# A change to a kernel

A Trainium2 kernel in raw Bass. Each change is traced through the code before it is run; then its result is given, and at the end why.

## The inputs

From the reference program:

~~~python
D_MODEL = 1024
BATCH = 1
SEQ = 2048
DEPTH = 1
CHUNK = 64
WINDOW = 128
WINDOW_CHUNKS = WINDOW // CHUNK
N_Q_HEADS = 8
N_KV_HEADS = 2
Q_PER_KV = N_Q_HEADS // N_KV_HEADS
HEAD_DIM = 64
ATTN_WIDTH = N_Q_HEADS * HEAD_DIM
KV_WIDTH = N_KV_HEADS * HEAD_DIM
SSM_WIDTH = D_MODEL // 2
SSM_GROUP = 16
SSM_GROUPS = SSM_WIDTH // SSM_GROUP
SSM_STATE = 64
DT_MIN = 1e-3
DT_MAX = 1e-1
N_BRANCHES = 2
IN_WIDTH = ATTN_WIDTH + 2 * KV_WIDTH + SSM_WIDTH + N_BRANCHES * D_MODEL
D_FF = 2816
CONV_WIDTH = 3
REL_BUCKETS = 32
REL_MAX_DIST = 128
RMS_EPS = 1e-6
NEG_INF = -1e30
kernel_name = "hybrid_swa_sink_s5_convffn_block"
~~~

The reference program's inputs, by name, type and shape:

~~~text
x: float32 [1, 2048, 1024]
w_in: float32 [1, 1024, 3328]
attn_sinks: float32 [1, 8]
w_attn_branch: float32 [1, 512, 1024]
lam_re: float32 [1, 32, 64]
lam_im: float32 [1, 32, 64]
log_dt: float32 [1, 32]
ssm_b_re: float32 [1, 32, 64, 16]
ssm_b_im: float32 [1, 32, 64, 16]
ssm_c_re: float32 [1, 32, 16, 64]
ssm_c_im: float32 [1, 32, 16, 64]
ssm_d: float32 [1, 512]
w_glu: float32 [1, 512, 512]
b_glu: float32 [1, 512]
w_ssm_branch: float32 [1, 512, 1024]
w_out: float32 [1, 1024, 1024]
rel_bias: float32 [32, 8]
norm_mix: float32 [1, 1024]
norm_ffn: float32 [1, 1024]
w_up: float32 [1, 1024, 5632]
conv_w: float32 [1, 3, 5632]
conv_b: float32 [1, 5632]
w_down: float32 [1, 2816, 1024]
norm_final: float32 [1024]
~~~

## The kernel

This version passes the check below. Parts that the changes do not touch are left out, as marked.

~~~python
from contextlib import ExitStack
import numpy as np
import concourse.bass as bass
from concourse import mybir
F32 = mybir.dt.float32
F32R = mybir.dt.float32r
I32 = mybir.dt.int32
BF16 = mybir.dt.bfloat16
ALU = mybir.AluOpType
ACT = mybir.ActivationFunctionType
AX = mybir.AxisListType
P = 128
SEQ, D = 2048, 1024
# ... lines 14 to 30 left out
N_IN, N_GATE, N_GLU, N_AB, N_OUT = 10, 2 * KD, 2, KD, KD
# ... lines 32 to 36 left out
U_OUT = U_AB + N_AB
U_FFN = U_OUT + N_OUT
U_TABLES = 12
U_UP = U_FFN
U_DN = U_UP + 2 * FT
PASSES = 2
ITEMS = PASSES * FT
UNITS = U_FFN + ITEMS
# ... lines 45 to 61 left out
def build(nc, A):
    with ExitStack() as ctx:
# ... lines 64 to 70 left out
        def wait(eng, s, v):
            if not isinstance(v, int) or v > 0:
# ... lines 73 to 124 left out
        wd = [(at(f"wd_hi{i}", a, [D], F32R), at(f"wd_lo{i}", a + 4, [D], F32R)) for i, a in enumerate((96, 104, 128, 136))]
# ... lines 126 to 129 left out
        w_raw = [at(f"w_raw{i}", 176 + 4 * i, [D]) for i in range(2)]
# ... lines 131 to 163 left out
        raw_in = [sem(f"raw_loaded{i}") for i in range(2)]
        raw_free = [sem(f"raw_free{i}") for i in range(2)]
        hi_made = sem("w_hi_made")
        w_ready = sem("w_ready")
# ... lines 168 to 267 left out
        apart = sem("pool_waits_apart")
# ... lines 269 to 336 left out
        def f(ap):
            return ap.bitcast(F32)
# ... lines 339 to 377 left out
        def _(sp):
            def load(n, b, unit):
                wait(sp, raw_free[b], n)
                src = A["wu"][bass.ds(unit, 1)].rearrange("u p n -> (u p) n")
                sp.dma_start(w_raw[b][:, :], src).then_inc(raw_in[b], 16)
# ... lines 383 to 406 left out
            def load_down(blk, i, c, k0):
                sp.wait_ge(raw_free[c % 2], i * 2 + (blk * (UNITS // 2) + U_FFN // 2 + c // 2))
                src = A["wu"][bass.ds(i * 4 + (U_DN + c - k0), 1)].rearrange("u p n -> (u p) n")
                sp.dma_start(w_raw[c % 2][:, :], src).then_inc(raw_in[c % 2], 16)
            def load_ff(blk, i, c, p):
                if not isinstance(i, int) or c >= 4:
# ... lines 413 to 415 left out
            def ffn_traffic(blk):
                x2 = A["x2"].rearrange("(n p) d -> p n d", p=P)
                for b in range(2):
                    sp.wait_ge(raw_free[b], blk * (UNITS // 2) + U_FFN // 2)
# ... lines 420 to 426 left out
                def period(i, c):
                    sp.wait_ge(*item(slot_ready, W22, blk, i, c))
                    load_pair(i, c + 2)
                    if not isinstance(i, int) or c:
# ... lines 431 to 446 left out
                store_ff(blk, 0, FT - 2)
                load_down(blk, 0, 2, 0)
                load_down(blk, 0, 3, 0)
                for k in range(4, 8):
                    load_down(blk, 0, k, 0)
                    load_ff(blk, 0, k, 0)
                    if k == 5:
                        store_ff(blk, 0, FT - 1)
                    if k == 7:
                        for b in range(2):
                            sp.wait_ge(ff_st[b], 16 * (blk + 1) * (FT // 2))
                        sp.wait_ge(x2_st, 16 * TT * (blk + 1))
                        for j in range(4):
                            sp.dma_start(xres[:, 2 * j:2 * j + 2, :], x2[:, 2 * j:2 * j + 2, :]).then_inc(x2_in[j], 16)
                        if blk + 1 < BLOCKS:
                            load_x(sp, blk + 1)
                with sp.Fori(2, 5) as i:
                    for c in range(4):
                        load_down(blk, i, c, 0)
                        load_ff(blk, i, c, 0)
                for k in range(20, 24):
                    load_down(blk, 0, k, FT * (k // FT))
                    load_ff(blk, 0, k, k // FT)
                with sp.Fori(6, 11) as i:
                    for c in range(4):
                        load_down(blk, i, c, FT)
                        load_ff(blk, i, c, 1)
            for blk in range(BLOCKS):
                if blk == 0:
                    sp.wait_ge(s5_in, 16 * N_S5_IN)
                    sp.wait_ge(set_in, 16 * N_SET_IN)
                    load_x(sp, 0)
                    load(0, 0, 0)
                    load(0, 1, 1)
                    sp.wait_ge(set_dve, 1)
                    sp.dma_start(A["tables"][:, :, TB_T:TB_V].rearrange("g p n -> p g n"),
                                 bc(zeros[:, :].unsqueeze(1), [P, PAIRS, 256])).then_inc(set_zero, 16)
                    for g in range(2):
                        rows = slice(SS * g, SS * g + SS)
                        for ri in range(2):
                            lo = TB_V + ri * 256 + (1 - g) * P
                            sp.dma_start(A["tables"][:, rows, lo:lo + P].rearrange("g p n -> p g n"),
                                         bc(zeros[rows, 0:P].unsqueeze(1), [SS, PAIRS, P])).then_inc(set_zero, 16)
                    for n in range(2, U_TABLES + 2):
                        load(n // 2, n % 2, n)
                        if n == U_TABLES - 1:
                            store_state_output()
                    store_first_order()
                first = U_TABLES // 2 + 1 if blk == 0 else 0
                with sp.Fori(first, U_FFN // 2) as i:
                    for b in range(2):
                        load(i + blk * (UNITS // 2), b, i * 2 + b)
                ffn_traffic(blk)
            sp.wait_ge(set_zero, 16 * 5)
            sp.wait_ge(bias_st, 16)
            sp.wait_ge(v_st, 16 * 4)
            sp.wait_ge(set_out, 16 * N_SET_OUT)
            sp.wait_ge(out_st, 16 * TT * BLOCKS)
        @block.gpsimd
        def _(pool):
            order = Order(chain_p)
            nc.gpsimd.memset(kprev[:, :], 0.0).then_inc(chain_p, 1)
            nc.gpsimd.memset(vprev[:, :], 0.0).then_inc(chain_p, 1)
            nc.gpsimd.memset(carry[:, :, :], 0.0).then_inc(chain_p, 1)
            def split(n_slot, n_all, b, hi, lo):
                pool.wait_ge(raw_in[b], n_slot * 16 + 16)
                pool.sem_inc(apart, 1)
                nc.gpsimd.tensor_copy(hi, w_raw[b][:, :]).then_inc(hi_made, 1)
                pool.wait_ge(hi_made, n_all + 1)
                nc.gpsimd.tensor_tensor(lo, w_raw[b][:, :], f(hi), ALU.subtract).then_inc(w_ready, 1)
                pool.wait_ge(w_ready, n_all + 1)
                pool.sem_inc(raw_free[b], 1)
            def ring(n_ring, n_slot, n_all, b):
                wait(pool, s_used, n_ring - 1)
                split(n_slot, n_all, b, w_hi[b][:, :, :].rearrange("p k n -> p (k n)"),
                      w_lo[b][:, :, :].rearrange("p k n -> p (k n)"))
            for blk in range(BLOCKS):
                u0, r0, h0 = blk * UNITS, blk * U_OUT, blk * UNITS // 2
                if blk == 0:
                    for b in range(2):
                        ring(0, 0, b, b)
                else:
                    pool.wait_ge(*item(prod_done, W22, blk - 1, 0, FT - 1))
                with pool.Fori(1 if blk == 0 else 0, U_OUT // 2) as i:
                    for b in range(2):
                        ring(i * 2 + (r0 + b), i + h0, i * 2 + (u0 + b), b)
                for k in range(N_OUT):
                    u = U_OUT + k
                    if k == 0:
                        pool.wait_ge(ybr_ready, (blk + 1) * 8)
                    if k == 4:
                        pool.wait_ge(s_used, r0 + U_OUT)
                    split(h0 + u // 2, u0 + u, u % 2, wo[k][0][:, :], wo[k][1][:, :])
                def half(j, i, c):
                    val, gate = pair_raw[c % 2]
                    small = sum_first if isinstance(i, int) and c == 0 else sums
                    src = {W11: val[:, 0:HK, :], W12: val[:, HK:, :], S1: small[0][:, :, :], S2: small[1][:, :, :],
                           S3: gate[:, 0:HK, :], S4: val[:, HK:, :], W22: gate[:, HK:, :]}[j]
                    if j in (W11, W12, W22):
                        pool.wait_ge(pair_in[c % 2], i * 32 + 32 * (blk * (FT // 2) + c // 2 + 1))
                    else:
                        pool.wait_ge(sum_made, i * 8 + (4 * (blk * FT + c) + j - S1 + 1))
                    if not isinstance(i, int) or c:
                        pool.wait_ge(*item(prod_done, j, blk, i, c - 1))
                    pool.sem_inc(apart, 1)
                    nc.gpsimd.tensor_copy(slot_hi[j][:, :, :], src).then_inc(slot_half[KIND[j]], 1)
                pool.wait_ge(s_used, r0 + U_OUT)
                for j in (W11, W12, S1, S2):
                    half(j, 0, 0)
                pool.wait_ge(o_done, (blk + 1) * TT)
                for j in (S3, S4, W22):
                    half(j, 0, 0)
                half(W11, 0, 1)
                half(W12, 0, 1)
                def period(i, c):
                    here = isinstance(i, int)
                    if not here or c:
                        half(W22, i, c)
                    if not here or c + 1 < FT:
                        half(S1, i, c + 1)
                        half(S2, i, c + 1)
                    if not here or c + 2 < FT:
                        half(W11, i, c + 2)
                        half(W12, i, c + 2)
                    if not here or c + 1 < FT:
                        half(S3, i, c + 1)
                        half(S4, i, c + 1)
                period(0, 0)
                period(0, 1)
                with pool.Fori(1, FT // 2 - 1) as i:
                    period(i, 0)
                    period(i, 1)
                period(0, FT - 2)
                period(0, FT - 1)
                def down_item(i, c):
                    if not isinstance(i, int):
                        pool.wait_ge(d_used, i * 4 + (blk * ITEMS + c - 3))
                    elif c == 0:
# ... lines 585 to 591 stand in the diff
                    for c in range(4):
                        down_item(i, c)
        @block.scalar
        def _(act):
            order = Order(chain_a)
            def copy(out, in_, s=None, n=1, **kw):
                ins = nc.scalar.activation(out, in_, kw.pop("func", ACT.Identity), **kw)
                if s is not None:
                    ins.then_inc(s, n)
                return ins
            s5_loads = [(lamr[:, :], A["lam_re"]), (lami[:, :], A["lam_im"]), (ldt[:, :], A["log_dt"]),
                        (bre[:, :, :], A["b_re"]), (bim[:, :, :], A["b_im"]), (cre[:, :, :], A["c_re"]), (cim[:, :, :], A["c_im"])]
            loads = [(ident[:, :], A["eye"]), (onehot[0:32, :], A["onehot"]), (relb[0:32, :], A["rel_bias"]),
                     (dskip[0:SC, :, :], A["ssm_d"]), (gain[:, :], A["norm_mix"]),
                     (bglu[:, :], A["b_glu"]), (convp[:, :, :, :], A["conv"]), (sink[:, 0, 0, :], A["sinks"][:, 0:2]),
                     (sink[:, 0, 1, :], A["sinks"][:, 0:2]), (sink[:, 1, 0, :], A["sinks"][:, 2:4]),
                     (sink[:, 1, 1, :], A["sinks"][:, 2:4])]
            for o, i in s5_loads:
                act.dma_start(o, i).then_inc(s5_in, 16)
            for o, i in loads:
                act.dma_start(o, i).then_inc(set_in, 16)
            assert len(s5_loads) == N_S5_IN and len(loads) == N_SET_IN
            act.wait_ge(set_pe, 1)
            copy(natb[0:QH, :], ps[0:QH, 3, 0:NREL], set_evac, 1)
            act.wait_ge(set_evac, 1)
            act.dma_start(A["bias_scr"], bc(natb[0:QH, :].unsqueeze(1), [QH, CH, NREL])).then_inc(bias_st, 16)
            act.wait_ge(set_dve, 2)
            copy(sm["sn"][:, :], sm["r"][:, :], func=ACT.Sin)
            copy(sm["sh"][:, :], sm["half"][:, :], set_act, 1, func=ACT.Sin)
            def load_bias(blk):
                heads = A["bias_scr"].rearrange("(g h) q r -> h g (q r)", h=2)
                act.wait_ge(bias_st, 16)
                act.wait_ge(set_zero, 16 * 5)
                for hp in range(2):
                    src = heads[hp][:, CH - 1:CH - 1 + CH * (NREL - 1)].rearrange("g (q r) -> q g r", q=CH)
                    rows = slice(CH * hp, CH * hp + CH)
                    act.dma_start(bias[rows, 2, :, :], src[:, :, 0:2 * CH]).then_inc(bias_in, 16)
                    act.dma_start(bias[rows, 1, :, 0:CH], src[:, :, CH:2 * CH]).then_inc(bias_in, 16)
                    act.dma_start(bias[rows, 1, :, CH:], src[:, :, 0:CH]).then_inc(bias_in, 16)
                    if blk == 0:
                        act.dma_start(bias[rows, 0, :, 0:CH], src[:, :, CH:2 * CH]).then_inc(bias_in, 16)
            def store_phases():
                act.wait_ge(set_dve, 3)
                act.dma_start(A["tables"][:, :, TB_C:TB_T].rearrange("g p n -> p g n"),
                              tcs[:, :, :, :].rearrange("p a b n -> p a (b n)")).then_inc(set_out, 16)
            def state_input():
                act.wait_ge(set_out, 16)
                for j in range(8):
                    act.wait_ge(set_pe, 1 + j + 1)
                    copy(wt[:, 2 * j:2 * j + 2].rearrange("p a b n -> p (a b n)"), ps[:, 2 + j % 4, :], set_evac, 1)
                act.wait_ge(set_evac, 9)
                act.dma_start(A["tables"][:, :, TB_W:TB_C].rearrange("g p n -> p g n"),
                              wt[:, :, :, :].rearrange("p a b n -> p a (b n)")).then_inc(set_out, 16)
            def first_order():
                for j in range(4):
                    act.wait_ge(set_pe, 9 + j + 1)
                    for g in range(2):
                        copy(kmat[0:SC, 4 * j:4 * j + 4, g, :], ps[0:SC, 4 + 2 * (j % 2) + g, :].rearrange("p (a n) -> p a n", a=4),
                             set_evac if g else None)
            def square(src, stat, i, sq, count):
                wait(act, sq, count - 1)
                nc.scalar.activation(junk[i % 2][:, :].bitcast(BF16), src, ACT.Square,
                                     accum_out=stat["ssq"][:, i:i + 1]).then_inc(sq, 1)
            def root(stat, var, std, count, lo, hi):
                act.wait_ge(var, count)
                copy(stat["std"][:, lo:hi], stat["var"][:, lo:hi], std, 1, func=ACT.Sqrt)
            def transposed_hi(blk, h):
                for n in range(8 * h, 8 * h + 8):
                    k = n % 8
                    act.wait_ge(tr_done, blk * 16 + n + 1)
                    copy(act_hi[:, k, h * HALF:(h + 1) * HALF], ps[:, 4 + n % 4, :], hi_done, 1, scale=gain[:, k:k + 1])
            def x_squares(blk, h):
                for i in range(4 * h, 4 * h + 4):
                    act.wait_ge(x_in[i // 2], 16 * (blk + 1))
                    square(x_half(blk, h)[:, i % 4, :], stat_x, i, sq_x, blk * TT + i)
            def x_root(blk, h):
                root(stat_x, var_x, std_x, 2 * blk + h + 1, 4 * h, 4 * h + 4)
            def out_square(blk, i):
                act.wait_ge(dn_evac, blk * TT + i + 1)
                square(xres[:, i, :], stat_o, i, sq_o, blk * TT + i)
# ... lines 672 to 674 left out
            for blk in range(BLOCKS):
# ... lines 676 to 866 left out
                def first_partial(i, c):
                    act.wait_ge(*item(prod_done, W11, blk, i, c))
                    if not isinstance(i, int) or c:
                        act.wait_ge(c11_out, at_pair(i, c, 0))
                    copy(part1[:, :], ps[:, banks(c)[0], :], part_out, 1)
                def second_partial(i, c):
                    act.wait_ge(*item(prod_done, S2, blk, i, c))
                    if not isinstance(i, int) or c:
                        act.wait_ge(c12_out, at_pair(i, c, 0))
                    copy(part2[:, :], ps[:, banks(c)[0], :], part_out, 1)
                def fifth_partial(i, c):
                    act.wait_ge(*item(prod_done, S1, blk, i, c))
                    if not isinstance(i, int) or c:
                        act.wait_ge(c22_out, at_pair(i, c, 0))
                    copy(part5[:, :], ps[:, banks(c)[2], :], part_out, 1)
                def conv_row(i, c):
                    if not isinstance(i, int) or c >= 2:
# ... lines 884 to 894 left out
                def gate_out_pair(i, c):
# ... lines 896 to 902 left out
                    act.sem_inc(apart_a, 1)
                    edge(i, c, 1)
                    centre(c, 1, z[:, HALF:], pre[1][:, 2 + HALF:]).then_inc(z_made, 1)
                def value_out_pair(i, c):
                    act.wait_ge(c12_out, at_pair(i, c))
                    if not isinstance(i, int) or c >= 2:
                        act.wait_ge(ff_st[c % 2], i * 16 + 16 * (blk * (FT // 2) + c // 2))
                    act.sem_inc(apart_a, 1)
# ... lines 911 to 917 left out
                def down_hi(i, c):
                    act.wait_ge(ffr_in[c % 4], i * 16 + 16 * (blk * (ITEMS // 4) + c // 4 + 1))
                    if not isinstance(i, int) or c >= 4:
# ... lines 921 to 939 left out
                def period(i, c):
                    here = isinstance(i, int)
# ... lines 942 to 993 left out
        def _(dve):
# ... lines 995 to 1016 left out
            def norm_scale(stat, lo, hi, sq, sq_count, var, std, part):
# ... lines 1018 to 1022 left out
                dve.sem_inc(var, 1)
# ... lines 1024 to 1029 left out
            def transposed_lo(blk, h):
                for n in range(8 * h, 8 * h + 8):
# ... lines 1032 to 1034 left out
                    stt(act_lo[:, k, cols], ps[:, 4 + n % 4, :], gain[:, k:k + 1], f(act_hi[:, k, cols]),
                        ALU.mult, ALU.subtract).then_inc(act_ready, 1)
# ... lines 1037 to 1078 left out
            def cmul(outr, outi, ar, ai, br_, bi_, t1, t2, conj=False, negate=False):
                link(tt(t1, ar, br_, ALU.mult))
                link(tt(t2, ai, bi_, ALU.mult))
                link(tt(outr, t1, t2, ALU.add if conj else ALU.subtract))
                link(tt(t1, ar, bi_, ALU.mult))
                link(tt(t2, ai, br_, ALU.mult))
                if negate:
                    link(stt(outi, t1, -1.0, t2, ALU.mult, ALU.subtract))
                else:
                    link(tt(outi, t1, t2, ALU.subtract if conj else ALU.add))
# ... lines 1089 to 1113 left out
            dve.sem_inc(set_dve, 1)
# ... lines 1115 to 1134 left out
            dve.sem_inc(set_dve, 1)
# ... lines 1136 to 1138 left out
            dve.sem_inc(set_dve, 1)
# ... lines 1140 to 1144 left out
            for blk in range(BLOCKS):
# ... lines 1146 to 1153 left out
                for i in range(TT + 2):
                    if i < TT:
# ... lines 1156 to 1169 left out
                        tt(dif[b][:, :], sk, mx8[b][:, :], ALU.subtract).then_inc(max_ready, 1)
# ... lines 1171 to 1178 left out
                    if i >= 2:
# ... lines 1180 to 1182 left out
                        tt(attn_lo[:, :, cols].rearrange("p j (a q) -> p j a q", a=2),
                           ps[:, 2 + m % 2, :].rearrange("p (a j q) -> p j a q", a=2, j=4),
                           f(attn_hi[:, :, cols]).rearrange("p j (a q) -> p j a q", a=2), ALU.subtract).then_inc(attn_ready, 1)
# ... lines 1186 to 1190 left out
                for n in range(PAIRS + 1):
# ... lines 1192 to 1216 left out
                    if n < PAIRS:
                        dve.wait_ge(sin_read, blk * PAIRS + n + 1)
                        tt(s_rot[b][:, 0, :], s_tmp[b][:, 0, :], s_tmp2[b][:, 1, :], ALU.add)
                        order.mark(tt(s_rot[b][:, 1, :], s_tmp[b][:, 1, :], s_tmp2[b][:, 0, :], ALU.subtract))
                        rot_at[n] = order.n
                    if last >= 0:
# ... lines 1223 to 1227 left out
                        tt(h[:, 0, 1:NCH + 1], t1[:, 0, :], t2[:, 1, :], ALU.subtract)
# ... lines 1229 to 1234 left out
                for n in range(8):
# ... lines 1236 to 1238 left out
                    tt(yT_lo[:, kt, :].rearrange("p (n t) -> p t n", t=STEP)[sel], ps[:, 2 + n % 6, :].rearrange("p (t n) -> p t n", t=4),
                       f(yT_hi[:, kt, :]).rearrange("p (n t) -> p t n", t=STEP)[sel], ALU.subtract).then_inc(y_ready, 1)
                dve.wait_ge(y_ready, (blk + 1) * 8)
                for n in range(9):
# ... lines 1243 to 1249 left out
                    if n >= 1:
# ... lines 1251 to 1253 left out
                        tt(ybr_lo[:, m, cols], glu_y[b][:, :], f(ybr_hi[:, m, cols]), ALU.subtract).then_inc(ybr_ready, 1)
                for m in range(KD):
# ... lines 1256 to 1266 left out
                    tt(act_lo[:, m, :], ga[:, :], f(act_hi[:, m, :]), ALU.subtract).then_inc(act_ready, 1)
# ... lines 1268 to 1275 left out
                def later(i, c):
                    return not isinstance(i, int) or c > 0 or blk > 0
                def weight_sum(j, i, c):
                    val, gate = pair_raw[c % 2]
                    a11, a12, a21, a22 = val[:, 0:HK, :], val[:, HK:, :], gate[:, 0:HK, :], gate[:, HK:, :]
                    first, second = sum_first if isinstance(i, int) and c == 0 else sums
# ... lines 1282 to 1286 left out
                        tt(first[:, :, :], a21, a22, ALU.add).then_inc(sum_made, 1)
                    elif j == S2:
                        dve.wait_ge(sum_made, made + 1)
                        if later(i, c):
                            dve.wait_ge(*item(slot_ready, S2, blk, i, c - 1))
                        tt(second[:, :, :], first[:, :, :], a11, ALU.subtract).then_inc(sum_made, 1)
                    elif j == S3:
                        tt(a21, a11, a21, ALU.subtract).then_inc(sum_made, 1)
                    else:
                        dve.wait_ge(sum_made, made + 2)
                        dve.wait_ge(*item(slot_ready, W12, blk, i, c))
                        tt(a12, a12, second[:, :, :], ALU.subtract).then_inc(sum_made, 1)
                def slot_low(j, i, c):
                    val, gate = pair_raw[c % 2]
                    small = sum_first if isinstance(i, int) and c == 0 else sums
                    src = {W11: val[:, 0:HK, :], W12: val[:, HK:, :], S1: small[0][:, :, :], S2: small[1][:, :, :],
                           S3: gate[:, 0:HK, :], S4: val[:, HK:, :], W22: gate[:, HK:, :]}[j]
                    dve.wait_ge(*item(slot_half, j, blk, i, c))
                    tt(slot_lo[j][:, :, :], src, f(slot_hi[j][:, :, :]), ALU.subtract).then_inc(slot_ready[KIND[j]], 1)
                def late(i):
                    return xres[:, i, :] if i < TT - 1 else x_last[:, :]
                def ffn_scaled(p):
                    lo, hi = FFN_PARTS[p]
                    norm_scale(stat_f, lo, hi, sq_f, blk * TT + hi, var_f, std_f, blk * len(FFN_PARTS) + p + 1)
                    if p == 0:
                        dve.wait_ge(gffn_in, 16 * (blk + 1))
                    if hi < TT:
                        dve.wait_ge(x2_st, 16 * (blk * TT + hi))
                    for i in range(lo, hi):
                        stt(late(i), xres[:, i, :], stat_f["rstd"][:, i:i + 1], gffn[:, :], ALU.mult, ALU.mult).then_inc(xf_ready, 1)
                def token_sum(t, i):
                    early, high = xres[:, i, :], late(HK + i)
                    if t == 0:
                        dve.wait_ge(xf_ready, blk * TT + HK + i + 1)
                        dve.wait_ge(ftr_done, blk * OPERANDS + KD)
                        ins = tt(early[:, 0:HALF], high[:, 0:HALF], early[:, 0:HALF], ALU.subtract)
                    elif t == 1:
                        dve.wait_ge(tok_ready, blk * 16 + token_no(0, i))
                        ins = tt(t2tok[:, i, :], high[:, HALF:], early[:, 0:HALF], ALU.subtract)
                    elif t == 2:
                        if i == HK - 1:
                            dve.wait_ge(x2_st, 16 * TT * (blk + 1))
                        ins = tt(xres[:, HK + i, 0:HALF], high[:, HALF:], high[:, 0:HALF], ALU.subtract)
                    else:
                        dve.wait_ge(tok_ready, blk * 16 + token_no(1, i))
                        ins = tt(early[:, HALF:], early[:, HALF:], t2tok[:, i, :], ALU.subtract)
                    ins.then_inc(tok_ready, 1)
                def operand_low(lo, hi):
                    for m in range(lo, hi):
                        dve.wait_ge(fhi_done, blk * OPERANDS + m + 1)
                        high, low = operand(m)
                        tt(low, ps[:, operand_bank(m), :], f(high), ALU.subtract).then_inc(f_act, 1)
                def c11(i, c):
                    dve.wait_ge(part_out, part_no(1, blk, i, c))
                    dve.wait_ge(*item(prod_done, W12, blk, i, c))
                    if later(i, c):
                        dve.wait_ge(far_done, conv_no(0, blk, i, c - 1))
                    tt(pre[0][:, 2:2 + HALF], part1[:, :], ps[:, banks(c)[1], :], ALU.add).then_inc(c11_out, 1)
                def c22(i, c):
                    dve.wait_ge(part_out, part_no(2, blk, i, c))
                    dve.wait_ge(*item(prod_done, S3, blk, i, c))
                    if later(i, c):
                        dve.wait_ge(far_done, conv_no(1, blk, i, c - 1))
                    tt(pre[1][:, 2 + HALF:], part5[:, :], ps[:, banks(c)[0], :], ALU.add).then_inc(c22_out, 1)
                def c12(i, c):
                    dve.wait_ge(part_out, part_no(3, blk, i, c))
                    dve.wait_ge(*item(prod_done, S4, blk, i, c))
                    tt(pre[0][:, 2 + HALF:], part2[:, :], ps[:, banks(c)[2], :], ALU.add).then_inc(c12_out, 1)
                def conv_row(i, c):
                    v.tensor_copy(conv_v[c % 2][:, :], convp[:, bass.ds(i * 2 + c, 1)].rearrange("p a u c -> p (a u c)")).then_inc(row_v, 1)
                def near(n, i, c):
                    dve.wait_ge(z_made, conv_no(n, blk, i, c))
                    dve.wait_ge(row_v, at_pair(i, c))
                    z = zc[n][c % 2][:, :]
                    stt(z, pre[n][:, 1:T + 1], conv_v[c % 2][:, 4 * n + 1:4 * n + 2], z, ALU.mult, ALU.add).then_inc(near_done, 1)
                def far(n, i, c):
                    dve.wait_ge(near_done, conv_no(n, blk, i, c))
                    z = zc[n][c % 2][:, :]
                    stt(z, pre[n][:, 0:T], conv_v[c % 2][:, 4 * n:4 * n + 1], z, ALU.mult, ALU.add).then_inc(far_done, 1)
                def ff_mul(i, c):
# ... lines 1367 to 1373 stand in the diff
                    p, q = i // HK, i % HK
                    dve.wait_ge(x2_in[i // 2], 16 * (blk + 1))
                    if q < HK - 1:
                        dve.wait_ge(dn_done, (blk * PASSES + p) * (HK - 1) + q + 1)
                    else:
                        dve.wait_ge(d_used, blk * ITEMS + (p + 1) * FT)
                    tt(xres[:, i, :], xres[:, i, :], ps[:, 2 * q:2 * q + 2, :].rearrange("p a n -> p (a n)"), ALU.add).then_inc(dn_evac, 1)
                dve.wait_ge(act_ready, (blk + 1) * 24)
                weight_sum(S1, 0, 0)
                weight_sum(S2, 0, 0)
                for j in (W11, W12, S1, S2):
                    slot_low(j, 0, 0)
                weight_sum(S3, 0, 0)
                weight_sum(S4, 0, 0)
                residual(0, 4)
                ffn_scaled(0)
                residual(4, 6)
                operand_low(0, KD)
                ffn_scaled(1)
                for t in range(4):
                    for i in range(2):
                        token_sum(t, i)
                residual(6, 7)
                ffn_scaled(2)
                for t in range(4):
                    token_sum(t, 2)
                residual(7, 8)
                slot_low(S3, 0, 0)
                slot_low(S4, 0, 0)
                ffn_scaled(3)
                token_sum(0, 3)
                token_sum(1, 3)
                slot_low(W11, 0, 1)
                token_sum(2, 3)
                token_sum(3, 3)
                slot_low(W12, 0, 1)
                operand_low(8, 12)
                slot_low(W22, 0, 0)
                conv_row(0, 0)
                operand_low(12, 16)
                operand_low(16, 20)
                weight_sum(S1, 0, 1)
                operand_low(20, 24)
                slot_low(S1, 0, 1)
                weight_sum(S2, 0, 1)
                operand_low(24, 28)
                if blk == 0:
                    v.memset(pre[0][:, 0:2], 0.0)
                    v.memset(pre[1][:, 0:2], 0.0)
                def period(i, c):
                    here = isinstance(i, int)
                    first, last, end = here and c == 0, here and c + 2 >= FT, here and c + 1 >= FT
                    if first:
                        c22(i, c)
                    else:
                        conv_row(i, c)
                        slot_low(W22, i, c)
                    if not end and not first:
                        weight_sum(S1, i, c + 1)
                    if not first:
                        near(1, i, c - 1)
                    if not end and not first:
                        slot_low(S1, i, c + 1)
                        weight_sum(S2, i, c + 1)
                    if not first:
                        far(1, i, c - 1)
                    c11(i, c)
                    if not end:
                        slot_low(S2, i, c + 1)
                    else:
                        c22(i, c)
                        down_low(0, 0)
                        down_low(0, 1)
                    if not first:
                        ff_mul(i, c - 1)
                    if not last:
                        slot_low(W11, i, c + 2)
                    if not end:
                        weight_sum(S3, i, c + 1)
                    if not last:
# ... lines 1454 to 1507 left out
        def _(pe):
# ... lines 1509 to 1575 left out
            for blk in range(BLOCKS):
                w0 = blk * UNITS
                transposes(blk, 0)
                def proj(n):
                    u, h = n // 2, n % 2
                    if h == 0:
                        pe.wait_ge(w_ready, w0 + proj_unit(n) + 1)
# ... lines 1583 to 1588 left out
                def gate(n):
                    u, h = n // 2, n % 2
                    if h == 0:
                        pe.wait_ge(w_ready, w0 + gate_unit(u) + 1)
# ... lines 1593 to 1725 left out
                for n in range(8):
                    m, h = n // 2, n % 2
                    u = U_GLU + m // 2
                    pe.wait_ge(w_ready, w0 + u + 1)
# ... lines 1730 to 1733 left out
                for m in range(KD):
                    pe.wait_ge(w_ready, w0 + U_AB + m + 1)
# ... lines 1736 to 1752 left out
                for k in range(0, KD, 2):
                    for i0 in range(0, 4, 2):
                        if k == 0:
                            pe.wait_ge(mg_evac, blk * KD + (KD if i0 else KD - 1))
                        for kk in (k, k + 1):
                            if i0 == 0:
                                pe.wait_ge(act_ready, blk * 24 + 16 + kk + 1)
                                pe.wait_ge(w_ready, w0 + U_OUT + kk + 1)
# ... lines 1761 to 1780 left out
                def p1(i, c):
                    if not isinstance(i, int) or c >= 2:
                        pe.wait_ge(c21_out, at_pair(i, c, -1))
                    product(W11, i, c, banks(c)[0], True)
                def p2(i, c):
                    if not isinstance(i, int) or c >= 2:
                        pe.wait_ge(c11_out, at_pair(i, c, -1))
                    product(W12, i, c, banks(c)[1], True)
                def p5(i, c):
                    if not isinstance(i, int) or c >= 2:
# ... lines 1791 to 1825 left out
                def period(i, c):
                    p5(i, c)
                    p6(i, c)
                    if not isinstance(i, int) or c + 1 < FT:
# ... lines 1830 to 1840 left out
                def down_wait(i, c):
                    pe.wait_ge(w_ready, i * 4 + (w0 + U_FFN + c + 1))
                    pe.wait_ge(ff_ready, i * 4 + (blk * ITEMS + c + 1))
                def down_bank(c, bank, first, last):
                    q, half = bank // 2, bank % 2
                    tok, cols = slice(q * P, (q + 1) * P), slice(half * HALF, (half + 1) * HALF)
                    hi, lo = wd[c % 4]
# ... lines 1848 to 1959 left out
~~~

## The check

Each version is built for the chip and then run in the instruction-level simulator with its race detector on. The run must end, and the outputs must be finite and agree with the reference within bounds. A version can fail by a data race, a semaphore race, a deadlock, NaN or inf, wrong values, a read of memory that it has not written, or a refusal by the build. The simulator fills memory that was never written with NaN and refuses most reads of bytes that still belong to an earlier tile.

## Change 1, to the kernel above

~~~diff
--- before.py
+++ after.py
@@ -585,7 +585,13 @@
                         pool.wait_ge(*item(prod_done, S1, blk, 0, FT - 1))
                     elif c == 2:
                         pool.wait_ge(*item(prod_done, S3, blk, 0, FT - 1))
-                    split(i * 2 + (h0 + U_FFN // 2 + c // 2), i * 4 + (u0 + U_FFN + c), c % 2, wd[c % 4][0][:, :], wd[c % 4][1][:, :])
+                    n_slot, n_all, b = i * 2 + (h0 + U_FFN // 2 + c // 2), i * 4 + (u0 + U_FFN + c), c % 2
+                    if isinstance(i, int):
+                        split(n_slot, n_all, b, wd[c % 4][0][:, :], wd[c % 4][1][:, :])
+                    else:
+                        pool.wait_ge(raw_in[b], n_slot * 16 + 16)
+                        pool.sem_inc(apart, 1)
+                        nc.gpsimd.tensor_copy(wd[c % 4][0][:, :], w_raw[b][:, :]).then_inc(hi_made, 1)
                 for c in range(4):
                     down_item(0, c)
                 with pool.Fori(1, ITEMS // 4) as i:
@@ -1367,7 +1373,15 @@
                     dve.wait_ge(gelu_done, at_pair(i, c))
                     dve.wait_ge(far_done, conv_no(0, blk, i, c))
                     tt(zc[0][c % 2][:, :], zc[0][c % 2][:, :], zc[1][c % 2][:, :], ALU.mult).then_inc(ff_done, 1)
+                def weight_low(i, c):
+                    n_all = i * 4 + (blk * UNITS + U_FFN + c)
+                    dve.wait_ge(hi_made, n_all + 1)
+                    tt(wd[c % 4][1][:, :], w_raw[c % 2][:, :], f(wd[c % 4][0][:, :]), ALU.subtract).then_inc(w_ready, 1)
+                    dve.wait_ge(w_ready, n_all + 1)
+                    dve.sem_inc(raw_free[c % 2], 1)
                 def down_low(i, c):
+                    if not isinstance(i, int) or c >= 4:
+                        weight_low(i, c)
                     dve.wait_ge(ffhi_done, i * 4 + (blk * ITEMS + c + 1))
                     tt(ff_lo[c % 4], ff_raw[c % 4], f(ff_hi[c % 4]), ALU.subtract).then_inc(ff_ready, 1)
                 def down_add(i):
~~~

### Trace

1. Hunk by hunk.
   - Hunk 1, `down_item` on pool: with integer `i` (items 0 to 3) the full `split` stays. With register `i` (items 4 and up) pool does only the hi copy into `wd[c % 4][0]` with an increment of `hi_made`. Pool's low subtract, its `w_ready` increment and wait, its `hi_made` wait and its `raw_free[b]` increment are gone there.
   - Hunk 2, DVE: the new `weight_low` waits on `hi_made`, writes `wd[c % 4][1]` from `w_raw[c % 2]`, increments `w_ready`, waits on it, then increments `raw_free[c % 2]`. `down_low` calls it for a register `i` or `c >= 4`.

2. Are the operands legal and written? The new `tt` reads `w_raw` (F32, SBUF) and the bitcast `wd` hi, and writes `wd` lo (F32R, SBUF). All span the same partitions in full, so the two inputs start in one quadrant. DVE may read and write SBUF, and both inputs have D elements. `weight_low` is defined before `down_low` and captures `blk` from the same loop. The names are closed; no memory is added.

3. Is the raw data present when DVE reads it? Item 4: pool executes `pool.wait_ge(raw_in[b], n_slot * 16 + 16)`, copies, and increments `hi_made`. DVE waits for `n_all + 1`. Only pool increments `hi_made`, once per unit. With `ITEMS = PASSES * FT`, D_FF 2816 and P 128, FT is 22 and ITEMS is 44. Item 4 of block 0 waits for U_FFN+5, reachable only after its own copy if pool completions keep unit order. Pool no longer waits for each copy, but item 5's copy also needs its own raw load. The Trainium skill says cores run ahead individually, while an instruction completes when all eight have signalled; each core processes its queue in order, so copy 5 cannot complete before copy 4.

4. Can wd be overwritten too early? For register items pool first waits `d_used >= i*4 + blk*ITEMS + c - 3`: item 4 needs 1, item 20 needs 17, item 43 needs 40. Thus the previous user of slot `c % 4` is finished before hi, and through `hi_made` before DVE writes lo. Closed by that wait.

5. Can `w_raw` be reloaded too early? `load_down` for item 6 waits on `raw_free[0]`, counting items through 4. DVE posts that increment after `dve.wait_ge(w_ready, n_all + 1)`. It holds only if that threshold proves that DVE's own subtract finished, so the producers of `w_ready` must be examined.

6. Handover from pool to DVE inside a block. Item 3 is a pool `split`; pool waits `w_ready >= U_FFN + 4` before going on to item 4's hi copy. DVE's increment for item 4 waits for that copy. The order is pool 3, hi copy 4, DVE 4. From item 4 to 43, DVE alone increments and waits after each one. No fault at this handover, provided `down_low` visits each item once in order; its call sites after the first two are left out.

7. Could the new dependence form a cycle? Item 6's raw load needs DVE's item 4 low, which needs pool's item 4 copy, which needs d_used 1, an earlier item. `weight_low(k)` stands before `down_low(k)`'s `ffhi_done` wait. SP does `load_down(k)` and then `load_ff(k)`; the former needs only raw slot k-2. For k = 7, `load_x` and the x2 waits follow that item's loads. Printed lines show no cycle; the unseen placement of `down_add` is not decided here.

8. Handover from DVE back to pool at the block boundary. Is there more than one block? The BLOCKS definition is left out, but SEQ is 2048, the visible code handles eight 128-token rows (`residual(7, 8)`, `x2` grouped by P, `act_hi` in two 512-column halves), and `if blk + 1 < BLOCKS` and the `blk - 1` branch exist. A block is 1024 tokens, so two blocks follow.

9. Trace block 0's end. Items 42 (b=0) and 43 (b=1) have their hi copies made by pool, which then leaves its loop without waiting for either low. In block 1 it waits on `prod_done` of block 0, item FT-1, which was satisfied before the down phase. Then `ring(U_OUT, ...)` waits `s_used >= U_OUT - 1`, also long met. `split` next waits for `raw_in[0]` of unit 0.

10. What does that raw load wait for? SP's `load(i + blk * (UNITS // 2), b, ...)` with i = 0, b = 0 waits `raw_free[0] >= UNITS/2`. The last increment of `raw_free[0]` comes from DVE's item 42. Item 43 feeds `raw_free[1]`, awaited only by the next load, b = 1. SP's preceding `load_down` and `load_ff` for item 43 do not need DVE to have processed item 43.

11. Follow both branches from DVE's item 42 increment. DVE still has `ffhi_done` for 42, the ff low, then `weight_low` for 43, posting the increment that should bring `w_ready` to UNITS. Meanwhile SP can load unit 0, and pool can copy hi, wait on `hi_made` at UNITS+1 (its own increments), and execute the subtract with `.then_inc(w_ready, 1)`. Nothing on that path waits for `w_ready >= UNITS`. Before the change pool's own wait after item 43 supplied it. The two increments are unordered.

12. Which waits can be misled? PE's `down_wait` for item 43 waits `w_ready >= UNITS`. DVE's `weight_low` for 43 waits for the same value before freeing `w_raw[1]`. From UNITS-1, either DVE's item 43 or pool's unit 0 can meet it. Then PE could read `wd[3]` lo while DVE writes it, or SP could be told to reload `w_raw[1]` during the subtract. PE also waits on `ff_ready`, posted by DVE after `weight_low` 43, which narrows the PE case; the semaphore count stays ambiguous. DVE's own wait is open on its face, since its subtract can be unfinished when pool's increment arrives.

13. Does `raw_free` suffer similarly? Pool's block 1 increments on `raw_free[b]` follow a raw load that waited for every earlier increment of that same b. The item 3 to item 5 transition is ordered by pool's queue and `hi_made`. These stay sound.

14. Weighing. The load takes 2 µs or more, so DVE probably gets there first in time and the values may be right, but nothing enforces that order. A detector that checks increment ordering should report `w_ready` at the block boundary. A data race is secondary, and deadlock is possible only through unseen call placement. The forecast is a semaphore race on `w_ready`, between DVE's item 43 and pool's first unit of block 1.

Verdict before the run: it fails with a semaphore race (chance of passing: 14 in 100).

### Result

The version failed with a semaphore race.

~~~text
SemaphoreRace: DVE (I-6226) waits for semaphore $105 w_ready >= 88, which can be met by DVE (I-6224) (incremented it to 88) and also by Pool (I-1489) (incremented it to 89): on hardware the wait may pass after either.
~~~

## Trying a fix

Steps 11 and 12 found it: I-6226 is the `w_ready` wait in `weight_low` for item 43, I-6224 its subtract (88, one `UNITS`), I-1489 pool's unit 0 (89). Pool must wait for `w_ready` at `u0` before block 1's first `ring`, covering PE's wait too.

~~~diff
--- before.py
+++ after.py
@@ -528,4 +528,5 @@
                 else:
                     pool.wait_ge(*item(prod_done, W22, blk - 1, 0, FT - 1))
+                    pool.wait_ge(w_ready, u0)
                 with pool.Fori(1 if blk == 0 else 0, U_OUT // 2) as i:
                     for b in range(2):
~~~

With `u0` equal to 88 in block 1, pool's increment to 89 comes after DVE's increment to 88, so neither DVE's nor PE's wait for 88 can be met early. No count changes. DVE's item 43 needs pool's earlier hi copy and nothing of pool's block 1, so no cycle shows. The remaining risk is a second fault hidden behind the first, perhaps in `hi_made`, whose increments now follow one another by pool's queue order alone. Chance of passing: 87 in 100.

The patched version passed the check.

The run confirms that the fault is gone in the simulator; the patched version was not run on a chip. The added wait cures it: it orders Pool's first increment of block 1 after DVE's last of block 0. It gives up one small overlap that the change had opened, since unit 0's hi copy now waits as well, though only its low subtract raises `w_ready`. Items 4 to 43 keep the division between Pool and DVE.

## Why change 1 failed

A wait for at least a count needs each increment that it did not count, and that could meet it in place of a counted one, to be ordered after the wait, or after the increments that it counted. The race detector in the check enforces this.

Before the change, `pool.wait_ge(w_ready, n_all + 1)` in `split` and Pool's own program order gave that order from one block to the next.

On a chip (not run), a false pass lets `raw_free[1]` rise while DVE's subtract is reading `w_raw[1]`. SP may then reload it, and the low half can come out wrong. The window is narrow, but nothing closes it. PE's wait at 88 is also covered by `ff_ready`, which DVE posts later.

The trace in hindsight. The forecast was right, and for the real cause. Steps 10 to 12 decided it and hold: step 11 found the path on which "Nothing on that path waits for `w_ready >= UNITS`", and step 12 named DVE's own wait at that value. Recounted: 44 + 43 + 1 = 88 for the wait, `u0` = 88 for Pool's first unit and 89 after it, `raw_free[0]` at 44 after item 42. Step 8 inferred two blocks because the definition of `BLOCKS` is left out; Pool's increment to 89 bears out a second block. Steps 6 and 7 left open the unseen calls of `down_low` and `down_add`, on which the try's "no cycle shows" rests too; the pass of the patched version shows that they neither deadlock nor miscount in the simulator. The freeing of raw slots by DVE stays in the patched version, now ordered.

To carry over. When some increments of a shared counting semaphore move from one engine to another, trace the return handover at the next outer iteration as well: where the first engine's next increment could meet a wait in place of one that the wait counts, it must be ordered after that wait, or after the increments which that wait counted, the other engine's last one included. A removed wait may have supplied that order.
